# A change to a kernel

A Trainium2 kernel in Tile. Each change is traced through the code before it is run; then its result is given, and at the end why.

## The inputs

From the reference program:

~~~python
D_MODEL = 1024
BATCH = 1
SEQ = 512
DEPTH = 2
DEC_BATCH = 8
DEC_SEQ = 16
PAST_LEN = 256
CHUNK = 64
N_PREV_CHUNKS = 8
WINDOW = N_PREV_CHUNKS * CHUNK
BAND = (N_PREV_CHUNKS + 1) * CHUNK
N_HEADS = 8
HEAD_DIM = 64
ATTN_W = N_HEADS * HEAD_DIM
CONV_W = 512
CONV_K = 3
REL_CLIP = 128
N_REL = 2 * REL_CLIP + 1
D_FF = 2816
EPS = 1e-6
NEG_INF = -1e30
IN_COLS = 3 * CONV_W + 3 * ATTN_W + 2 * D_MODEL
kernel_name = "hybrid_shortconv_chunkband_macaron_step"
_drawn_inputs = setup_inputs
def setup_inputs(seed: int = 0) -> dict:
    key = jax.random.key(seed)
    ks = jax.random.split(key, 24)
    f32 = jnp.float32
    kv_rows = min(WINDOW, PAST_LEN)
    def nrm(k, shape, scale):
        return jax.random.normal(k, shape, f32) * scale
    def gain(k, shape):
        return 1.0 + 0.02 * jax.random.normal(k, shape, f32)
    return {
        "x_prompt": nrm(ks[0], (BATCH, SEQ, D_MODEL), 1.0),
        "x_sample": nrm(ks[1], (DEC_BATCH, DEC_SEQ, D_MODEL), 1.0),
        "cache_k": nrm(ks[2], (DEPTH, DEC_BATCH, kv_rows, N_HEADS, HEAD_DIM), 1.0),
        "cache_v": nrm(ks[3], (DEPTH, DEC_BATCH, kv_rows, N_HEADS, HEAD_DIM), 1.0),
        "state_conv": nrm(ks[4], (DEPTH, DEC_BATCH, CONV_K - 1, CONV_W), 1.0),
        "norm_ffn1": gain(ks[5], (DEPTH, D_MODEL)),
        "w_ffn1_gu": nrm(ks[6], (DEPTH, D_MODEL, 2 * D_FF), D_MODEL ** -0.5),
        "w_ffn1_down": nrm(ks[7], (DEPTH, D_FF, D_MODEL), D_FF ** -0.5),
        "norm_mix": gain(ks[8], (DEPTH, D_MODEL)),
        "w_in": nrm(ks[9], (DEPTH, D_MODEL, IN_COLS), D_MODEL ** -0.5),
        "b_gate": nrm(ks[10], (DEPTH, 2 * D_MODEL), 0.02),
        "w_conv": nrm(ks[11], (DEPTH, CONV_K, CONV_W), CONV_K ** -0.5),
        "rel_bias": nrm(ks[12], (DEPTH, N_HEADS, N_REL), 0.1),
        "w_conv_out": nrm(ks[13], (DEPTH, CONV_W, D_MODEL), CONV_W ** -0.5),
        "w_attn_out": nrm(ks[14], (DEPTH, ATTN_W, D_MODEL), ATTN_W ** -0.5),
        "w_o": nrm(ks[15], (DEPTH, D_MODEL, D_MODEL), D_MODEL ** -0.5),
        "norm_ffn2": gain(ks[16], (DEPTH, D_MODEL)),
        "w_ffn2_gu": nrm(ks[17], (DEPTH, D_MODEL, 2 * D_FF), D_MODEL ** -0.5),
        "w_ffn2_down": nrm(ks[18], (DEPTH, D_FF, D_MODEL), D_FF ** -0.5),
        "norm_final": gain(ks[19], (D_MODEL,)),
    }
def setup_inputs(seed=0):
    import zlib
    import numpy as np
    out = dict(_drawn_inputs(seed))
    spreads = {}
    factors = {'norm_ffn1': 3.304,
     'b_gate': 29.241,
     'rel_bias': 20.466,
     'norm_ffn2': 5.412,
     'norm_final': 8.049}
    for name, (base, spread) in spreads.items():
        noise = np.random.default_rng([zlib.crc32(name.encode()), seed]).standard_normal(out[name].shape)
        drawn = base * np.exp(spread * noise) if base else spread * noise
        out[name] = __import__('jax').numpy.asarray(drawn.astype(out[name].dtype))
    for name, factor in factors.items():
        out[name] = (out[name] * factor).astype(out[name].dtype)
    return out
~~~

## The kernel

This version passes the check below. Parts that the changes do not touch are left out, as marked.

~~~python
from contextlib import ExitStack
import numpy as np
import concourse.bass as bass
import concourse.tile as tile
from concourse import mybir
from concourse._compat import with_exitstack
from concourse.masks import make_identity
F32 = mybir.dt.float32
F32R = mybir.dt.float32r
AF = mybir.ActivationFunctionType
ALU = mybir.AluOpType
PSUM = bass.MemoryType.PSUM
# ... lines 13 to 16 left out
NB = 8
TS = 16
T = SEQ + NB * TS
HT = T // 2
# ... lines 21 to 26 left out
KT = D // P
# ... lines 28 to 54 left out
    at = 0
# ... lines 56 to 60 left out
    at, n = chunk_at(name, j)
    return n == 4 and at >= FFNS[name][1] and at + n < FT
def ffn_order(name):
    chunks, plain = FFNS[name]
    out, held, j0 = [], [], 0
    for n in chunks:
        ms = list(range(KT)) if held else []
        step = max(2, -(-KT // n))
        for j in range(j0, j0 + n):
            out.append(("std" if j < plain else "gu", j))
            if ms and by_seven(name, held[0]):
                while ms and (j - j0 in ROWS or j == j0 + n - 1):
                    out.append(("rows", (ms[:4], held)))
                    ms = ms[4:]
                    if j < j0 + n - 1:
                        break
            elif ms:
                out.append(("down", [(m, held) for m in ms[:step]]))
                ms = ms[step:]
        held = list(range(j0, j0 + n))
# ... lines 81 to 100 left out
        held = 0
# ... lines 102 to 121 left out
        held = 0
# ... lines 123 to 137 left out
def trunk(ctx: ExitStack, tc: tile.TileContext, xin, wst, small, pbias, samplebias, kcache, vcache,
# ... lines 139 to 144 left out
    wp = ctx.enter_context(tc.tile_pool(name="wp", bufs=3))
    tp = ctx.enter_context(tc.tile_pool(name="tp", bufs=4))
# ... lines 147 to 164 left out
        return tp.tile([P, UW], F32, tag="t", name=name)[:, :T]
# ... lines 166 to 176 left out
    assert len(fourth) == wst.shape[0]
    raws, ready = [], []
    sums, pool, spool = {}, [None], [None]
    def load(i):
        while len(raws) <= i:
# ... lines 182 to 185 left out
                raw = wp.tile([P, CH], F32, tag="raw", name=f"raw{n}", bufs=3)
# ... lines 187 to 227 left out
    def prep(i):
        if i < len(ready) or i >= len(slabs):
            return
        assert i == len(ready)
        parts = source(i)
        hi = wp.tile([P, CH], F32R, tag="whi", name=f"whi{i}", bufs=3)
        lo = wp.tile([P, CH], F32R, tag="wlo", name=f"wlo{i}", bufs=3)
# ... lines 235 to 241 left out
    def flush():
        for lo, src, hi in pending:
            DVE.tensor_tensor(out=lo, in0=src, in1=hi.bitcast(F32), op=ALU.subtract)
        pending.clear()
    used = [0]
    def slab(hold=False):
# ... lines 248 to 250 left out
        while len(ready) < min(i + 2, len(slabs)):
# ... lines 252 to 267 left out
    class Tiles:
# ... lines 269 to 271 left out
        def take(self):
            if self.at == self.n:
                self.cur, (kind, _, width) = slab(hold[0])
                assert kind == "plain"
# ... lines 276 to 279 left out
    tiles = Tiles()
# ... lines 281 to 288 left out
    def steps(ps, ops, at=()):
# ... lines 290 to 295 left out
    def product(ps, ops, at=()):
        for _ in steps(ps, ops, at):
            pass
    def block(ps, s, half, ops, ks, start, stop):
        for kp in ks:
# ... lines 301 to 321 left out
            raws.append(wp.tile([P, CH], F32, tag="raw", name="raw0", bufs=3))
# ... lines 323 to 377 left out
    class Expand(Stats):
        def __init__(self, fp, name, goff):
# ... lines 380 to 384 left out
            self.sq = self.rest = None
            self.known = False
        def final(self, m, square=True):
# ... lines 388 to 409 left out
            else:
# ... lines 411 to 418 left out
                def rest():
                    ACT.copy(hi[:, 0:3], O[:, 0:3])
                    self.late.append((lo[:, 0:3], O[:, 0:3], hi[:, 0:3]))
                    if end:
                        self.flush()
                self.rest = rest
                if not end:
                    rest()
# ... lines 427 to 430 left out
        def flush(self):
            for lo, src, hi in self.late:
                DVE.tensor_tensor(out=lo, in0=src, in1=hi.bitcast(F32), op=ALU.subtract)
            self.late.clear()
# ... lines 435 to 467 left out
    def opening(fp, name, goff, n, put, tails):
# ... lines 469 to 471 left out
        whi, wlo = (wp.tile([P, CH], F32R, tag=f"w{t}", name=f"w{t}0", bufs=3) for t in ("hi", "lo"))
# ... lines 473 to 511 left out
        at = {2: {4: begun}, 3: {1: lambda: ex.spread([att(f"nbc{name}_{a}")[:, :HT] for a in range(2)])}}
        for i in range(2 * n):
# ... lines 514 to 537 left out
            if i == max(made):
                ex.rest()
# ... lines 540 to 549 left out
        ex.rest = None
        return ex
    def seven(n, bank, X, c1, u2, c5, first, second, third, last):
        def new(i):
            return bank(f"m{i}{n}")[:, :HT]
        def mul(ps, s, half, x, start):
            for ks in (range(NP // 2), range(NP // 2, NP)):
                block(ps, s, half, x, ks, start, True)
# ... lines 558 to 563 left out
        with soon():
            ACT.copy(c1, pa)
        pb = new("b")
        yield from mul(pb, s, 1, X["21"], True)
        with soon():
            first(pb)
# ... lines 570 to 588 left out
    def gate_up(fp, n, ex, first, tails, put, j, pair, later, at):
        pa, pb, pc = (att(f"p{i}{n}")[:, :HT] for i in "abc")
        def cap(name):
            return fp.tile([P, 2, HT], F32, tag="cap", name=f"{name}{n}", bufs=5)
        def mul(ps, s, half, x, ks, start, stop):
            block(ps, s, half, lambda kp: tuple(z[:, x] for z in ex.ops[kp]), ks, start, stop)
        def spot(name):
            step(later, f"g{at}{name}")
        every, most, end = range(NP), range(NP - 1), range(NP - 1, NP)
        g, u = tmp(f"g{n}"), tmp(f"u{n}")
        t1, t2 = slice(0, HT), slice(HT, T)
        both = cap("c1_")
        c1, u2, c5 = both[:, 0], both[:, 1], cap("c5_")[:, 0]
        rho = ex.rho
        if first:
# ... lines 604 to 606 left out
            ACT.copy(c1, pa)
            if ex.rest:
                ex.rest()
# ... lines 610 to 617 left out
            if new:
                mul(pb, s0, 1, X21, most, True, True)
                mul(pa, s1, 0, XN6, most, False, True)
                mul(pb, s0, 1, X21, end, True, True)
                mul(pa, s1, 0, XN6, end, False, True)
            else:
                mul(pa, s1, 0, XN6, every, False, True)
                mul(pb, s0, 1, X21, every, True, True)
            ACT.copy(u2, pa)
            add(u[:, t1], pb, c1)
# ... lines 628 to 654 left out
        else:
            s0 = quiet()
            mul(pa, s0, 0, X11, every, True, True)
            ACT.copy(c1, pa)
            prep(used[0] + 1)
            spot("e1")
# ... lines 661 to 663 left out
            spot("e2")
            flush()
            mul(pb, s0, 1, X21, every, True, True)
            add(u[:, t1], pb, c1)
# ... lines 668 to 671 left out
            spot("e3")
# ... lines 673 to 675 left out
            spot("e4")
# ... lines 677 to 686 left out
        DVE.tensor_tensor(out=g[:, t1], in0=pa, in1=rho[:, t1], op=ALU.mult)
        ACT.activation(g, g, AF.Silu, scale=-1.0)
        spot("e7")
# ... lines 690 to 706 left out
    class Pair:
# ... lines 708 to 710 left out
        def product(self, n, u, g, hi, lo):
# ... lines 712 to 716 left out
            else:
# ... lines 718 to 721 left out
                self.work = self.rest()
# ... lines 723 to 732 left out
        def rest(self):
            E, O = self.E, self.O
            for o, a, b in ((XN6, E[:, 1], O[:, 4]), (XT4, O[:, XN6], O[:, 3])):
                DVE.scalar_tensor_tensor(out=O[:, o], in0=a, scalar=-1.0, in1=b,
                                         op0=ALU.mult, op1=ALU.subtract)
            DVE.tensor_tensor(out=O[:, XT7], in0=O[:, 4], in1=E[:, 2], op=ALU.subtract)
            yield
            hi, lo = (hp.tile([P, T], F32R, tag=f"h{i}", name=f"t{i}{self.name}") for i in ("hi", "lo"))
            ACT.copy(halves(hi), O[:, 1:3])
            yield
            self.low(halves(lo), halves(hi), O[:, 1:3])
            self.keep((XN6, XT7), hi, lo)
            yield
            hi, lo = (self.fp.tile([P, HT], F32R, tag=f"t4{i}{self.i}", name=f"t4{i}{self.name}", bufs=1)
                      for i in ("hi", "lo"))
            ACT.copy(hi, O[:, 0])
            yield
            self.low(lo, hi, O[:, 0])
            self.keep((XT4,), hi, lo)
            yield
    def step(later, place):
        for p in later:
            while p.done < 5 and p.spots[p.done] == place:
                next(p.work)
                p.done += 1
    def down_rows(fp, n, ms, pairs, tails, later):
        A, B = (acc(f"d{i}{n}") for i in "ab")
        a, b = ([z[:, u, :HT] for u in range(2)] for z in (A, B))
        c = [att(f"dc{n}_{u}")[:, :HT] for u in range(2)]
        t1, t2 = slice(0, HT), slice(HT, T)
        second = ms[0] > 0
# ... lines 764 to 786 left out
        def rows(r, cols):
            return xall[:, ms[r] : ms[r] + 3 : 2, cols]
# ... lines 789 to 796 left out
        c1 = stage("c1_", A)
# ... lines 798 to 804 left out
        take(B, 0, t1)
        send(c1, 0, t1)
# ... lines 807 to 826 left out
        take(A, 1, t1, -0.5)
        flush()
    def ffn(name, fp, ex, goff, after, end=False):
# ... lines 830 to 843 left out
        for what, a in ffn_order(name):
# ... lines 845 to 862 left out
            if what == "rows":
                ms, js = a
                down_rows(fp, f"{name}_{js[0]}_{ms[0]}", ms, [pairs[j] for j in js[::2]], tails, later)
# ... lines 866 to 876 left out
            for m, js in a:
                if js[0] == last and m < 2 and first_two:
                    if m == 0:
                        two_pd = [acc(f"pd{name}_{js[0]}_{i}") for i in range(2)]
                        ws = [[tiles.take() for _ in js] for i in range(2)]
                        for ks in (js[:-1], js[-1:]):
                            for p, w in zip(two_pd, ws):
                                for j in ks:
# ... lines 885 to 894 left out
                if not done:
                    flush()
                if nxt:
                    nxt.final(m)
        hold[0] = False
        if not nxt:
            flush()
        mode.close()
        return nxt
    def mixer(l, after):
        with tc.tile_pool(name=f"yp{l}", bufs=1, reuse_waits="tile") as yp, \
             tc.tile_pool(name=f"op{l}", bufs=1, reuse_waits="tile") as op:
            yas = yp.tile([P, CT, T], F32, name=f"ya{l}")
            h, st, stats = norm(yp, f"m{l}", O_GM + l * KT, yas[:, 0, :])
            rr = st.rr
            yc = yp.tile([P, CT, T], F32, name=f"yc{l}")
            ycp = [yc[:, 2 * i : 2 * i + 2] for i in range(CT // 2)]
            ycs = [yc[:, i] for i in range(CT)]
            spool[0] = op
            ops = Operands(l, op, h, ycs, [yas[:, c, :] for c in range(1, CT)])
            t1, t2 = slice(0, HT), slice(HT, T)
            cs = st.caps[:, t1], st.caps[:, t2], op.tile([P, HT], F32, name=f"c5{l}")
            gates = {}
            def sigmoid(g, m, scale=1.0):
                bg = O_BG + l * 2 * KT + m
                ACT.activation(g, g, AF.Sigmoid, bias=sm[:, bg : bg + 1], scale=scale)
            layout(f"a{l}", 0)
            with tc.tile_pool(name=f"mp{l}", bufs=2, reuse_waits="tile") as mp:
                cn = mp.tile([P, CT, 2 * (1 + NB)], F32, name=f"cn{l}", bufs=1)
                rr2 = mp.tile([P, T], F32, name=f"rr2{l}", bufs=1)
                def pair(n, *given):
                    return seven(f"{l}_{n}", pr, ops.X, *cs, *given)
                def upper(u):
                    return lambda pb: add(u[:, t1], pb, cs[0]), lambda pc: add(u[:, t2], pc, cs[1])
                def lower(g, scale=-1.0):
                    def by(c, src):
                        DVE.scalar_tensor_tensor(out=g[:, c], in0=src, scalar=scale, in1=rr[:, c],
                                                 op0=ALU.mult, op1=ALU.mult)
                    def second(pa):
                        add(g[:, t2], pa, cs[2])
                        by(t2, g[:, t2])
                    return second, lambda pa: by(t1, pa)
                def both(n, u, g, third, last, scale=-1.0):
                    (up1, up2), (lo2, lo1) = upper(u), lower(g, scale)
                    def end1(pc):
                        up2(pc)
                        third()
                    def end2(pa):
                        lo1(pa)
                        last()
                    return pair(n, up1, lo2, end1, end2)
                def gate_pair(m):
                    u, g = gates[m], gates[m + 1] = tmp(f"g{l}_{m}"), tmp(f"g{l}_{m + 1}")
                    def third():
                        DVE.tensor_tensor(out=u, in0=u, in1=rr, op=ALU.mult)
                        sigmoid(u, m)
                    return both(f"g{m}", u, g, third, lambda: sigmoid(g, m + 1))
                def others():
                    DVE.tensor_tensor(out=rr2, in0=rr, in1=rr, op=ALU.mult)
                    for c in range(0, CT, 2):
                        for i in range(c, c + 2):
                            yield from conv(l, i, pair, upper, cs[2], rr2, cn, ycs[i])
                        u, g = tmp(f"b{l}_{c}"), tmp(f"b{l}_{c + 1}")
                        def third():
                            DVE.tensor_tensor(out=u, in0=u, in1=rr, op=ALU.mult)
                            DVE.tensor_tensor(out=ycs[c], in0=ycs[c], in1=u, op=ALU.mult)
                        def last():
                            DVE.tensor_tensor(out=ycs[c + 1], in0=ycs[c + 1], in1=g, op=ALU.mult)
                        yield from both(f"b{c}", u, g, third, last)
                    POOL.dma_start(co[l], cn)
                    yield from gate_pair(0)
                with tc.manual_schedule(engines={mybir.EngineType.PE}):
                    attention(l, h, st, stats, ops, mp, yas, ycp, both, others())
            layout(f"g{l}", 1)
            with tc.tile_pool(name=f"gp{l}", bufs=1, reuse_waits="tile") as gp, \
                 tc.manual_schedule(engines=ORDERED):
                hold[0] = True
                mo = outputs(l, gp, ops.X, st, cs, yc, yas, sigmoid, gates)
        ex = after()
        with tc.manual_schedule(engines=ORDERED):
# ... lines 975 to 984 stand in the diff
                else:
                    po = acc(f"po{l}_{m}")
                    product(po, mo)
                ex.weights(m)
                DVE.tensor_tensor(out=halves(x[m]), in0=two(po), in1=halves(x[m]), op=ALU.add)
                if m < KT - 1:
                    flush()
                ex.final(m)
        return ex
    class Operands:
        def __init__(self, l, pool, h, first, second):
            self.l, self.h = l, h
            self.ts = [tuple(pool.tile([P, 3, HT], F32R, name=f"t{i}{l}_{kp}") for i in ("hi", "lo"))
                       for kp in range(NP)]
            self.a = [halves(z) for z in first]
            self.b = [halves(second[kp % len(second)]) for kp in range(NP)]
            t1, t2 = slice(0, HT), slice(HT, T)
            of_h = lambda odd, c: lambda kp: tuple(z[:, c] for z in h[2 * kp + odd])
            made = lambda i: lambda kp: tuple(z[:, i] for z in self.ts[kp])
            self.X = {"11": of_h(0, t1), "T5": of_h(0, t2), "21": of_h(1, t1), "22": of_h(1, t2),
                      "N6": made(0), "T7": made(1), "T4": made(2)}
        def gains(self, kp):
            e, o = (O_GM + self.l * KT + k for k in (2 * kp, 2 * kp + 1))
            return sm[:, e : e + 1], sm[:, o : o + 1], less[:, o - O_GM : o - O_GM + 1]
        def minus(self, out, a, s, b):
            DVE.scalar_tensor_tensor(out=out, in0=a, scalar=s, in1=b, op0=ALU.mult, op1=ALU.subtract)
        def parts(self, hi, lo, z):
            ACT.copy(hi, z)
            DVE.tensor_tensor(out=lo, in0=z, in1=hi.bitcast(F32), op=ALU.subtract)
        def early(self, kp):
            a, b = self.a[kp], self.b[kp]
            ge, _, no = self.gains(kp)
            ACT.activation(b[:, 1], x[2 * kp][:, HT:], AF.Copy, scale=ge)
            self.minus(a[:, 1], x[2 * kp][:, :HT], ge, b[:, 1])
            self.minus(a[:, 0], x[2 * kp + 1][:, HT:], no, a[:, 1])
            self.parts(*(z[:, 0] for z in self.ts[kp]), a[:, 0])
        def late(self, kp):
            a, b = self.a[kp], self.b[kp]
            _, go, no = self.gains(kp)
            self.minus(b[:, 0], x[2 * kp + 1][:, HT:], go, b[:, 1])
            self.minus(b[:, 1], x[2 * kp + 1][:, :HT], no, a[:, 0])
            self.parts(*(z[:, 1:3] for z in self.ts[kp]), b)
        def t5(self, kp):
            self.parts(*(z[:, HT:] for z in self.h[2 * kp]), self.a[kp][:, 1])
    def outputs(l, gp, X, st, cs, yc, yas, sigmoid, gates):
        rr, t1, t2 = st.rr, slice(0, HT), slice(HT, T)
        spare = gp.tile([P, CT, T], F32, name=f"mm{l}")
        mm = [z[:, i] for z in (yc, spare) for i in range(CT)]
        x11, x21, x22, xN6, xT5, xT7, xT4 = (X[i] for i in ("11", "21", "22", "N6", "T5", "T7", "T4"))
        c1, u2, c5 = cs
# ... lines 1035 to 1047 stand in the diff
            DVE.tensor_tensor(out=out, in0=out, in1=g, op=ALU.mult)
        def gate_pair(m):
            n = f"{l}_{m}"
            pa, pb, pc = (att(f"q{i}{n}")[:, :HT] for i in "abc")
            if m % 6 == 4:
                u, g = (gp.tile([P, T], F32, tag="g", name=f"g{n}{i}", bufs=2) for i in "ab")
            else:
                u, g = tmp(f"g{n}"), tmp(f"g{n}_1")
            gates[m], gates[m + 1] = u, g
            s0 = quiet()
            block(pa, s0, 0, x11, every, True, True)
            ACT.copy(c1, pa)
            prep(used[0] + 1)
            flush()
            spot()
            block(pb, s0, 1, x21, every, True, True)
            ACT.copy(u[:, t1], pb)
            accumulate(u[:, t1], c1)
            s1 = slab(True)[0]
            flush()
            block(pa, s1, 0, xN6, every, False, True)
            ACT.copy(u2, pa)
            spot()
            block(pc, s1, 1, xT5, every, True, True)
            ACT.copy(c5, pc)
            s2 = slab(True)[0]
            spot()
            block(pa, s2, 0, xT7, every, False, True)
            ACT.copy(g[:, t2], pa)
            accumulate(g[:, t2], c5)
            flush()
            ahead()
            block(pc, s2, 1, x22, every, False, True)
            ACT.copy(u[:, t2], pc)
            accumulate(u[:, t2], u2)
            s3 = slab(True)[0]
            block(pa, s3, 0, xT4, every, False, True)
            DVE.tensor_tensor(out=g[:, t1], in0=pa, in1=rr[:, t1], op=ALU.mult)
            flush()
            spot()
            def finish():
                times(u, rr)
# ... lines 1090 to 1096 stand in the diff
            pairs = [{k: (hi[:, i, c], lo[:, i, c]) for c, k in enumerate((XT5, XT7, XT4, XN6, X11, X21, X22))}
                     for i in range(2)]
            def low(i, c, z):
                DVE.tensor_tensor(out=lo[:, i, c], in0=z, in1=hi[:, i, c].bitcast(F32), op=ALU.subtract)
            def blocks():
                ACT.copy(hi[:, :, 4], v[:, :, 0, 0])
                for i in range(2):
                    ACT.copy(hi[:, i, 5:7], v[:, i, 1])
                low(slice(0, 2), 4, v[:, :, 0, 0])
                DVE.tensor_tensor(out=v[:, :, 0, 0], in0=v[:, :, 0, 0], in1=v[:, :, 0, 1], op=ALU.subtract)
            def sums():
                for i in range(2):
                    low(i, slice(5, 7), v[:, i, 1])
                DVE.tensor_tensor(out=v[:, :, 0, 1], in0=v[:, :, 1, 1], in1=v[:, :, 0, 1], op=ALU.subtract)
                for a, b in ((v[:, :, 0, 0], v[:, :, 1, 1]), (v[:, :, 1, 1], v[:, :, 1, 0])):
                    DVE.scalar_tensor_tensor(out=b, in0=a, scalar=-1.0, in1=b, op0=ALU.mult, op1=ALU.subtract)
            def parts():
                for i in range(2):
                    ACT.copy(hi[:, i, :4], v[:, i].rearrange("p o t c -> p (o t) c"))
            def lows():
                for i in range(2):
                    low(i, slice(0, 4), v[:, i].rearrange("p o t c -> p (o t) c"))
            jobs.extend([blocks, sums, parts, lows])
            return pairs
        def unit(name, m0, pairs, to, direct):
            n = f"{name}{l}_{m0}"
            A, B = (acc(f"{i}{n}") for i in "ab")
            C = [att(f"c{i}{n}")[:, :HT] for i in range(2)]
            a, b = ([z[:, i, :HT] for i in range(2)] for z in (A, B))
            def mul(ps, s, half, kind, start):
                for i in range(2):
                    for k, pair in enumerate(pairs):
                        kp = half * NP + 2 * i + k
                        wh, wl = (z[:, kp * P : (kp + 1) * P] for z in s)
                        xh, xl = pair[kind]
                        for j, (w, y) in enumerate(((wh, xh), (wh, xl), (wl, xh))):
                            PE.matmul(ps[i], w, y, start=start and k == 0 and j == 0,
                                      stop=k == 1 and j == 2, skip_group_check=True)
            def copy(out, ps, scale=1.0):
                for d, z in ((out, two(A if ps is a else B)),) if ps is not C else zip((out[:, 0], out[:, 1]), C):
                    ACT.activation(d, z, AF.Copy, scale=scale)
            def put(r, c, ps, z, scale=1.0):
                out = to[:, r::2, c]
                if direct:
                    for d, s, e in (((out, two(A if ps is a else B), z),) if ps is not C
                                    else [(out[:, i], C[i], z[:, i]) for i in range(2)]):
                        DVE.scalar_tensor_tensor(out=d, in0=s, scalar=scale, in1=e, op0=ALU.mult, op1=ALU.add)
                else:
                    copy(out, ps, scale)
                    accumulate(out, z)
            s0 = quiet()
            mul(a, s0, 0, X11, True)
            copy(z0[:, :, t1], a)
            prep(used[0] + 1)
            begin()
            flush()
            spot()
            mul(b, s0, 1, X21, True)
            put(0, t1, b, z0[:, :, t1])
            s1 = slab(True)[0]
            flush()
            mul(a, s1, 0, XN6, False)
            copy(z0[:, :, t2], a)
            spot()
            mul(C, s1, 1, XT5, True)
            copy(z1, C, -1.0)
            s2 = slab(True)[0]
            spot()
            mul(a, s2, 0, XT7, False)
            put(1, t2, a, z1, -1.0)
            flush()
            ahead()
            mul(C, s2, 1, X22, False)
            put(0, t2, C, z0[:, :, t2])
            s3 = slab(True)[0]
            ahead()
            mul(a, s3, 0, XT4, False)
            copy(to[:, 1::2, t1], a, -1.0)
            flush()
            spot()
        def weigh(name, m0, to, ms):
            for m in ms:
                i = m - m0
                times(to[:, i], gates[m + (KT if name == "ao" else 0)])
        def give(ms):
# ... lines 1182 to 1190 stand in the diff
                        then(ms)
                jobs.append(job)
# ... lines 1193 to 1199 stand in the diff
        unit("co", 4, xs, spare, False)
        later("co", 4, spare)
# ... lines 1202 to 1220 stand in the diff
        nt = T // P
        NQ = SEQ // P
        KS = PAST + TS
        bd = mp.tile([P, NB, npair, 2 * TS], F32, name=f"bd{l}", bufs=1)
        POOL.memset(bd, 0.0)
        ks = mp.tile([P, npair, NB * TS], F32, name=f"ks{l}", bufs=1)
        qa, ka = {}, {}
        def qk(p):
            q = qa[p] = mp.tile([P, T], F32, name=f"q{l}_{p}", tag="q")
            k = ka[p] = mp.tile([P, T], F32, name=f"k{l}_{p}", tag="k")
            def queries():
                DVE.scalar_tensor_tensor(out=q, in0=q, scalar=HD ** -0.5, in1=rr, op0=ALU.mult, op1=ALU.mult)
                for e in range(2):
                    r = slice(e * HD, (e + 1) * HD)
                    POOL.tensor_copy(bd[r, :, p, e * TS : (e + 1) * TS],
                                     q[r, SEQ:].rearrange("p (b t) -> p b t", b=NB))
            def keys():
                POOL.dma_start(ko[l, :, p, :], k)
                POOL.tensor_copy(ks[:, p, :], k[:, SEQ:])
            return both(f"qk{p}", q, k, queries, keys)
        def work():
            for p in range(1, npair):
                yield from qk(p)
            yield from others
        def fill(n):
            for _ in range(n):
                next(stream, None)
        rc = norms.r
        norms.bank = pr(f"nps{l}")
        pv = [att(f"pv{l}_{i}") for i in range(nt - 1)] + [pr(f"pv{l}_{nt - 1}")]
        for c in range(KT // 2):
            wh, wl = chunk()
            for kk in range(2):
                if (c, kk) in ((2, 0), (3, 1)):
                    stats[c - 2]()
                xh, xl = h[2 * c + kk]
                for t in range(nt):
                    for j, (w, xx) in enumerate(((wh, xh), (wh, xl), (wl, xh))):
                        PE.matmul(pv[t], xx[:, t * P : (t + 1) * P],
                                  w[:, kk * AW : (kk + 1) * AW],
                                  start=c == 0 and kk == 0 and j == 0,
                                  stop=c == KT // 2 - 1 and kk == 1 and j == 2)
        vs = [mp.tile([P, AW], F32, name=f"v{l}_{t}", bufs=1) for t in range(nt)]
        for t in (nt - 1, *range(nt - 1)):
            ACT.activation(vs[t], pv[t], AF.Copy, scale=rc[:, t : t + 1])
            POOL.dma_start(vo[l, t], vs[t])
        vnew = vs[NQ]
        for make, kp in ((ops.early, 0), (ops.early, 1), (ops.early, 2), (ops.late, 0), (ops.early, 3),
                         (ops.late, 1), (ops.late, 2), (ops.late, 3)):
            make(kp)
        for i, _ in enumerate(qk(0)):
            if i == 3:
                for kp in range(NP):
                    ops.t5(kp)
        stream = work()
        offs = [sum(P * (i + 1) for i in range(n)) for n in range(NQ)]
        weights = {}
        def scores(p):
            heads = [2 * p + e for e in range(2)]
            bias, ss, st = [], [], []
            for hh in heads:
                n = f"{l}_{hh}"
                bias.append(mp.tile([P, SEQ], F32, name=f"bias{n}", tag="bias"))
                POOL.dma_start(bias[-1], pbias[l, hh])
                POOL.memset(bias[-1][0:CHUNK, SEQ - CHUNK :], NEG)
                ss.append(mp.tile([P, offs[-1] + SEQ], F32, name=f"s{n}", tag="s") if p % 2
                          else ycp[hh % 2].rearrange("p a t -> p (a t)"))
                st.append(mp.tile([P, 4, NQ], F32, name=f"st{n}", tag="st", bufs=4))
            for rows in ((0, 2), (3,), (1,)):
                pss = [(pr if rows == (1,) else att)(f"pss{l}_{hh}_{rows[0]}") for hh in heads]
                spans, o = [], 0
                for i in rows:
                    spans.append((i, slice(o, o + (i + 1) * P)))
                    o = spans[-1][1].stop
                for i, c in spans:
                    for e in range(2):
                        r = slice(e * HD, (e + 1) * HD)
                        PE.matmul(pss[e][:, c], qa[p][r, i * P : (i + 1) * P], ka[p][r, : (i + 1) * P],
                                  start=True, stop=True)
                for i, c in spans:
# ... lines 1301 to 1357 left out
        held, ptx = {}, [None]
        def sscores(b):
# ... lines 1360 to 1371 left out
            for e, kc in enumerate(kcs):
                POOL.tensor_copy(kc[:, :, PAST:], ks[:, e * npair // 2 : (e + 1) * npair // 2, rows])
# ... lines 1374 to 1440 left out
    def conv(l, c, pair, upper, c5, rr2, cn, y):
        n = f"{l}_{c}"
        t1, t2 = slice(0, HT), slice(HT, T)
# ... lines 1444 to 1458 left out
        yield from pair(f"cv{c}", first, lambda pa: add(y[:, t2], pa, c5), third,
                        lambda pa: minus(u[:, 2 : 2 + HT], pa, ct[:, t1]))
# ... lines 1461 to 1470 left out
    class Final:
# ... lines 1472 to 1475 left out
        def all(self, ops):
# ... lines 1477 to 1479 left out
            A, B = PARTS
# ... lines 1481 to 1573 left out
def _stream(i):
# ... lines 1575 to 1581 left out
    for l in range(L):
        def ffn(name, gu, down):
# ... lines 1584 to 1586 left out
            for what, a in ffn_order(name):
# ... lines 1588 to 1597 left out
                elif what == "rows":
                    parts.append(chunks(held))
                    held = []
                    ms, js = a
                    parts.append(chunks([d[m][js[0] + o : js[-1] + 1 : 2] for r in range(2)
                                         for o in range(2) for m in ms[r::2]]))
# ... lines 1604 to 1612 left out
        held = []
# ... lines 1614 to 1685 left out
~~~

## The check

Each version is built for the chip and then run in the instruction-level simulator with its race detector on. The run must end, and the outputs must be finite and agree with the reference within bounds. A version can fail by a data race, a semaphore race, a deadlock, NaN or inf, wrong values, a read of memory that it has not written, or a refusal by the build. The simulator fills memory that was never written with NaN and refuses most reads of bytes that still belong to an earlier tile. Tile gives a tile its slot at its first write; tiles of one tag take their slots in the order in which the code first writes them, while other ready work may be reordered; a deadlock over slots is found when the kernel is built.

## Change 1, to the kernel above

~~~diff
--- before.py
+++ after.py
@@ -975,10 +975,11 @@
             hold[0] = True
             pos = [acc(f"po{l}_{m}") for m in range(2)]
             ws = [[tiles.take() for _ in mo] for _ in pos]
-            for ks in (range(KT // 2), range(KT // 2, KT)):
+            for ks in (range(KT // 2), (4, 6, 5, 7)):
                 for po, w in zip(pos, ws):
                     for k in ks:
                         multiply(po, w[k], mo[k], k == 0, k == KT - 1)
+            flush()
             for m in range(KT):
                 if m < 2:
                     po = pos[m]
@@ -1035,13 +1036,12 @@
         z0 = gp.tile([P, 2, T], F32, name=f"z0{l}")
         z1 = halves(st.caps)
         every = range(NP)
-        jobs, mo = [], []
+        jobs, mo = [], {}
         def spot():
             if jobs:
                 jobs.pop(0)()
-        def drain():
-            while jobs:
-                spot()
+        def rest():
+            pass
         def accumulate(out, z):
             POOL.dma_start(out, z, accum_op=ALU.add)
         def times(out, g, scale=1.0):
@@ -1090,7 +1090,7 @@
                 sigmoid(u, m)
                 times(g[:, t2], rr[:, t2])
                 sigmoid(g, m + 1, -1.0)
-            jobs.append(finish)
+            jobs.extend([rest, finish])
         def operands(src, name):
             v = src.rearrange("p (i o) (t c) -> p i o t c", o=2, t=2)
             hi, lo = (gp.tile([P, 2, 7, HT], F32R, tag=f"x{i}", name=f"{name}{i}{l}") for i in ("hi", "lo"))
@@ -1182,9 +1182,10 @@
             for m in ms:
                 hi, lo = (hp.tile([P, T], F32R, tag=f"h{i}", name=f"m{l}_{m}{i}") for i in ("hi", "lo"))
                 split(hi, lo, mm[m])
-                mo.append((hi, lo))
+                mo[m] = hi, lo
         def later(name, m0, to, then=None):
-            for ms in ((m0, m0 + 2), (m0 + 1, m0 + 3)):
+            jobs.append(rest)
+            for ms in ((m0 + 1, m0 + 3), (m0, m0 + 2)):
                 def job(ms=ms):
                     weigh(name, m0, to, ms)
                     if then:
@@ -1193,7 +1194,6 @@
         xs = operands(yc, "yc")
         gate_pair(2)
         gate_pair(4)
-        drain()
         unit("co", 0, xs, yc, False)
         later("co", 0, yc)
         gate_pair(6)
@@ -1202,19 +1202,18 @@
         xs = operands(yas, "ya")
         gate_pair(8)
         gate_pair(10)
-        drain()
         unit("ao", 0, xs, yas, False)
         later("ao", 0, yas, lambda ms: [accumulate(mm[m], yas[:, m]) for m in ms])
         gate_pair(12)
         gate_pair(14)
         jobs.extend([lambda: give((0, 1)), lambda: give((2, 3))])
         unit("ao", 4, xs, yas, True)
-        drain()
+        assert not jobs
         for m in (4, 6, 5, 7):
             times(yas[:, m - 4], gates[KT + m])
             add(mm[m], mm[m], yas[:, m - 4])
-        give(range(4, KT))
-        return mo
+            give((m,))
+        return [mo[m] for m in range(KT)]
     def attention(l, h, norms, stats, ops, mp, yas, ycp, both, others):
         rr = norms.rr
         npair = H // 2
~~~

### Trace

1. The hunks, in order.
   - Mixer tail: the second k range becomes `(4, 6, 5, 7)`, and a `flush()` is added before the m loop.
   - `outputs` head: `mo` becomes a dict, `drain` goes, and an empty `rest` appears.
   - `gate_pair`: queues `[rest, finish]` instead of `finish`.
   - `give`: stores `mo[m]`.
   - `later`: queues `rest` first, then the odd pair of m, then the even pair.
   - Three `drain()` calls go. An `assert not jobs` replaces the last one, `give((m,))` moves inside the loop, and a list in m order is returned.
   - Affected: the order of jobs, tags `t`, `g`, `xhi`/`xlo` and `hhi`/`hlo`, and the accumulation order in `pos`.

2. Mixer tail. KT = 1024/128 = 8. The k order is 0,1,2,3 for both tiles of `pos`, then 4,6,5,7. `k == 0` is still first and `k == KT - 1` is still last, so start and stop stay at the ends of each group. `w[k]` and `mo[k]` carry the same k, and the `take()` order is unchanged. The added `flush()` only moves `DVE.tensor_tensor` subtractions ahead of the first add. Their hi parts were queued by the takes above, and the matmuls that release older weights precede it.

3. Is the assert met? `gate_pair` calls `spot()` four times and `unit` four times.
   - After `operands(yc)`: blocks, sums, parts, lows. Gate 2 runs all four and leaves rest, finish2.
   - Gate 4 runs those two and leaves rest, finish4.
   - Unit co 0 runs both. `later` queues rest, job(1,3), job(0,2).
   - Gate 6 runs these three and leaves rest, finish6. Unit co 4 runs both.
   - `later` and `operands(yas)` queue rest, job(5,7), job(4,6), blocks, sums, parts, lows.
   - Gate 8 runs the first four. Gate 10 runs sums, parts, lows and gate 8's rest. Left: finish8, rest, finish10.
   - Unit ao 0 runs those three. `later` queues rest, job(1,3), job(0,2).
   - Gate 12 runs them and leaves rest, finish12. Gate 14 runs both and leaves rest, finish14; two gives follow.
   - Unit ao 4 has four spots for exactly four jobs.

   The list is empty at the assert.

4. Is every operand made before its matmul? `lows` for yc runs at gate 2's last spot, before unit co 0. `lows` for yas runs at gate 10's third spot, before unit ao 0. Unit ao 0 writes `yas` only after those reads. The second `xhi`/`xlo` tile is first written by `blocks` in gate 8, after unit co 4 has used the first one.

5. Is every gate finished before `weigh`? finish2 (gate 4) precedes the co 0 jobs. finish4 and finish6 precede the co 4 jobs. finish8 and finish10, in unit ao 0, precede the ao 0 jobs in gate 12. finish12, and finish14 at unit ao 4's second spot, precede the closing loop over gates 12 to 15. The values agree on all of these.

6. Slots of tag `t`: `tp` has `bufs=4`. The test `m % 6 == 4` sends gates 4,5 and 10,11 to tag `g`; the rest use `tmp`. When gate 6 starts, the four slots hold gates 0, 1, 2 and 3. They are read last by `times(to[:, i], gates[m + ...])` in the two co 0 jobs. The first write of u6 is `ACT.copy(u[:, t1], pb)`, after the first spot and before the second. Before the change, spot one ran job(0,2) and freed two slots. Now spot one is `rest`, and job(1,3) comes at spot two, later in the code than the write that needs its slot.

7. Does that close a cycle? The copy is on ACT and the freeing `times` is on DVE. The engines have separate instruction streams, as the Trainium skill's overview says, so DVE may reach job(1,3) while ACT waits. The job reads yc columns 1 and 3 and gates 1 and 3. The columns were written by unit co 0's copies and accumulating DMAs, issued earlier; the gates were finished in gate 4 or before. None of these stands behind u6's copy. POOL's `accumulate(u[:, t1], c1)` waits for u6, but the accumulates into yc that the job needs are ahead of it on POOL.

8. What stands on DVE between the two? Only the `flush()` after `s1 = slab(True)[0]`. If that slab prepares a new slab, and its hi copy is on ACT, the subtraction would wait for ACT work behind u6, and with both engines ordered that is a deadlock. The body of `prep`, `quiet` and the list `ORDERED` are left out. The printed `prep(used[0] + 1)` before spot one, already flushed, together with the loop `len(ready) < min(i + 2, ...)`, fits slab s1 finding its successor ready: if `used[0]` is one past s0 (index i), index i+2 is prepared, and the loop of s1 = i+1 asks only for that. If slab s1 prepares nothing more, the second flush is empty and there is no cycle. The point stays open, because the increment of `used` and the rest of `slab` are not printed.

9. Do the other tiles of `t` and `g` meet the same point?
   - Gate 8 takes the two slots left after gate 6.
   - Gate 10's tag `g` slots were freed by job(5,7) and job(4,6) in gate 8.
   - Gate 12 takes the slots of gates 6 and 7, read in gate 8.
   - Gate 14 takes those of gates 8 and 9, read in gate 12.

   Only gate 6 is tight. Its g6 is first written after spot three, when both jobs are placed.

10. `give` in the tail: m = 4, 6, 5, 7 each follow their own `add(mm[m], ...)`. m = 0 to 3 are given in unit ao 4, after their accumulates in gate 12. All eight keys exist when the list is built. The tile count in `hhi`/`hlo` is unchanged; only the order of the last four shifts, matching the matmuls' k order, and no tile is written again before its use.

11. Weighing: values, the job count, PSUM groups and operand lifetimes all close. The riskiest access is u6's first write at gate 6, whose slot is freed by a later DVE job. The printed lines let DVE get there without ACT, though an unseen preparation in slab s1 could turn it into a slot deadlock at build. The forecast is a pass, with that deadlock as the main alternative.

Verdict before the run: it passes the check (chance of passing: 56 in 100).

### Result

The version deadlocked.

~~~text
DeadlockException: Deadlock detected!
Tile g0_6_7536 (needed by I-7567, InstTensorCopy from kernel.py::1064) is waiting for a slot of tag 't' of pool 'tp' (bufs=4); all of that tag's slots are held by g0_0_6947, g0_1_6948, g0_2_1_7135, g0_2_7134.
Tile raw102_7733 (needed by I-7734, InstDMACopy from kernel.py::188) is waiting for a slot of tag 'raw' of pool 'wp' (bufs=3); all of that tag's slots are held by raw100_7601, raw101_7623, raw99_7492.
If the tiles on a line above must be live at the same time, raise bufs= for their tag or give some of them another tag.
  line 1666, in kernel: with tile.TileContext(nc) as tc:
~~~

## Trying a fix

Steps 6 to 8 found it: g0_6, wanted by the copy I-7567, is u6, and g0_0, g0_1, g0_2 and g0_2_1 are gates 0 to 3. Step 8's unseen preparation is the likely link, with raw102 stuck behind it. One job must free slots at spot one.

~~~diff
--- before.py
+++ after.py
@@ -1185,5 +1185,4 @@
                 mo[m] = hi, lo
         def later(name, m0, to, then=None):
-            jobs.append(rest)
             for ms in ((m0 + 1, m0 + 3), (m0, m0 + 2)):
                 def job(ms=ms):
@@ -1192,4 +1191,5 @@
                         then(ms)
                 jobs.append(job)
+            jobs.insert(-1, rest)
         xs = operands(yc, "yc")
         gate_pair(2)
~~~

Gate 6 now runs job(1,3) at spot one, so the slots of gates 1 and 3 are free for u6 and g6 before either is written. The empty job sits between the two real ones, so the queue length, every later position and the assert are unchanged. The odd columns are weighed one spot sooner, behind writes already issued. A second fault hidden by this one, perhaps in the reordered tail, is the main risk. Chance of passing: 80 in 100.

The patched version passed the check.

The run confirms that weighing the odd columns at gate 6's first spot clears the build; the patched version was not run on a chip. It cures the fault and keeps the change, giving up only the empty spot ahead of that job. "One job must free slots at spot one" is too strong: u6's copy and accumulate could instead follow the freeing jobs. The unseen preparation was a guess at left-out lines and remains unproven.

## Why change 1 failed

Tile gives a slot at a tile's first write, so with every slot of the tag held, that write has to wait for the last use of an older tile, here a read. The rule follows from the slot allocation and the printed `bufs=4`. Before the change, `later` put a weighing job at the head of the queue, and gate 6's first `spot()` ran it ahead of the write. What kept the build from reaching the freeing reads is not named by the message, and the list `ORDERED` and most of the bodies of `prep` and `slab` are not printed.

On a chip. The build stops while the instructions are being ordered, so no program exists and nothing reaches a chip.

The trace in hindsight. Step 6 found the exact fault: the job comes "later in the code than the write that needs its slot". Step 7 then dismissed it with "DVE may reach job(1,3) while ACT waits". The message refutes that for this build: the four gates still held their slots, so the freeing reads had not been placed. The step listed the inputs of job(1,3), but separate instruction streams do not show that nothing in front of the job on DVE waits for the write. Step 11 repeats the mistake in "The printed lines let DVE get there without ACT": the left-out lines could hold such a wait. The printed `manual_schedule(engines=ORDERED)` was enough to keep the suspicion alive.

Step 8 took the second `flush()` for empty. The runs neither confirm nor refute that, because the message does not name the flush and the patched version leaves it where it was. It was too weak a ground for a forecast of a pass. Step 9 is right that only gate 6 is tight: for each later gate pair, the last reads that free its slots are coded in an earlier gate. The job counts of step 3 recount correctly.

To carry over. When a change delays queued work that last reads tiles of a full tag, check that in code order at least one freeing read still precedes the next tile's first write. If none does, the order can still be sound, but only when Tile can place a freeing read without first placing anything that waits for that write. Under a manual schedule, check this for all that stands ahead of the read on its engine, and count left-out lines as unknown.
